# A change to a kernel

A Trainium2 kernel in Tile. Each change is traced through the code before it is run; then its result is given, and at the end why.

## The inputs

From the reference program:

~~~python
D_MODEL = 1024
BATCH = 1
SEQ = 512
DEPTH = 2
GRID_W = 64
CTX_LEN = 256
HEAD_DIM = 128
ROPE_THETA = 10000.0
EPS = 1e-6
NEG_INF = -1e30
RET_HEADS = 4
RET_DK = HEAD_DIM
RET_DV = HEAD_DIM
RET_WIDTH = RET_HEADS * RET_DV
RET_CHUNK = 128
ATT_Q_HEADS = 4
ATT_KV_HEADS = 2
ATT_GROUP = ATT_Q_HEADS // ATT_KV_HEADS
ATT_WIDTH = ATT_Q_HEADS * HEAD_DIM
ATT_KV_WIDTH = ATT_KV_HEADS * HEAD_DIM
WINDOW = 128
ATT_BLOCK = 128
EVEN_SPLITS = (RET_WIDTH, 2 * RET_WIDTH, 3 * RET_WIDTH, 4 * RET_WIDTH, 4 * RET_WIDTH + ATT_WIDTH, 4 * RET_WIDTH + ATT_WIDTH + ATT_KV_WIDTH)
EVEN_IN = 4 * RET_WIDTH + ATT_WIDTH + 2 * ATT_KV_WIDTH
EVEN_OUT = RET_WIDTH + ATT_WIDTH
HG_DK = 128
HG_HEADS = D_MODEL // HG_DK
HG_DV = D_MODEL // HG_HEADS
HG_FWIDTH = HG_HEADS * HG_DK
HG_VWIDTH = HG_HEADS * HG_DV
HG_CHUNK = 16
ODD_SPLITS = (HG_FWIDTH, 2 * HG_FWIDTH, 3 * HG_FWIDTH, 3 * HG_FWIDTH + HG_VWIDTH)
ODD_IN = 3 * HG_FWIDTH + 2 * HG_VWIDTH
MOE_GROUPS = 4
MOE_TOP_K = 2
~~~

The reference program's inputs, by name, type and shape:

~~~text
x: float32 [1, 512, 1024]
c: float32 [1, 1024]
ctx: float32 [1, 256, 1024]
c_ctx: float32 [1024]
ada_w: float32 [2, 1024, 6144]
ada_b: float32 [2, 6144]
norm_w: float32 [2, 2, 1024]
final_norm_w: float32 [1024]
ev_w_in: float32 [1, 1024, 3072]
ev_w_out: float32 [1, 1024, 1024]
ret_decay_raw: float32 [1, 2, 4]
att_sink: float32 [1, 4]
od_w_in: float32 [1, 1024, 5120]
od_w_out: float32 [1, 1024, 1024]
hg_lb_logits: float32 [2, 1024]
hg_norm_w: float32 [1, 128]
moe_wg: float32 [2, 1024, 4]
moe_bg: float32 [2, 4]
moe_we: float32 [2, 4, 1024, 8]
moe_be: float32 [2, 4, 8]
moe_w1: float32 [2, 32, 1024, 512]
moe_w3: float32 [2, 32, 1024, 512]
moe_w2: float32 [2, 32, 512, 1024]
~~~

## The kernel

This version passes the check below. Parts that the changes do not touch are left out, as marked.

~~~python
import math
from contextlib import ExitStack
import numpy as np
import concourse.bass as bass
import concourse.tile as tile
from concourse import mybir
F32 = mybir.dt.float32
F16 = mybir.dt.float16
BF = mybir.dt.bfloat16
I32 = mybir.dt.int32
AF = mybir.ActivationFunctionType
ALU = mybir.AluOpType
AX = mybir.AxisListType
PSUM = bass.MemoryType.PSUM
DRAM = bass.MemoryType.DRAM
D = 1024
NCTX = 256
NX = 512
NT = 768
SCALE = 128 ** -0.5
EPS = 1e-6
NE = 32
CAP = 96
NOV = 16
NCOL = NE + NOV
NF = 8
BIG = 1.0e6
WS = 2.0 ** 10
HS = 2.0 ** 5
YS = (2.0 ** 4, 2.0 ** 2)
UN = 1.0 / (WS * HS)
QS = 2.0 ** 4
PS = 2.0 ** 10
CONST_COLS = {}
def const_arrays():
    out = {}
    def put(group, name, a):
        a = np.asarray(a, np.float32)
        parts = out.setdefault(group, [])
        CONST_COLS[name] = (group, sum(p.shape[1] for p in parts), a.shape[1])
        parts.append(a)
    p = np.arange(128)
    rows = lambda a: np.tile(np.asarray(a)[None, :], (128, 1))
# ... lines 44 to 52 left out
    col = np.tile(np.arange(64, dtype=np.float32), 8)
# ... lines 54 to 69 left out
CONSTS = const_arrays()
class Pinned:
    def __init__(s, tc, eng):
        s.tc, s.eng = tc, eng
    def __getattr__(s, name):
        return lambda *a, **k: s.tc.keep_in_program_order(getattr(s.eng, name)(*a, **k))
class Kern:
    def __init__(s, ctx, tc, A):
        s.tc, s.nc, s.A, s.ctx = tc, tc.nc, A, ctx
        s.dbg = {k[4:]: v for k, v in A.items() if k.startswith("dbg_")}
        s.tog = 0
    def dump(s, name, view_out, tile_ap):
        if name in s.dbg:
            s.nc.gpsimd.dma_start(view_out(s.dbg[name]), tile_ap)
    def copy(s, out, in_, scale=None):
        s.tog ^= 1
        if s.tog:
            s.nc.scalar.activation(out, in_, AF.Copy, scale=1.0 if scale is None else scale)
        elif scale is None:
            s.nc.vector.tensor_copy(out, in_)
        else:
            s.nc.vector.tensor_scalar(out, in_, scale, None, op0=ALU.mult)
    def pool(s, name, bufs=1, side=None, psum=False):
        kw = dict(space=PSUM) if psum else {}
        return s.tc.tile_pool(name=name, bufs=bufs, side=side, reuse_waits="tile", **kw)
    def wtile(s, name):
        s.wn += 1
        r = s.rings[s.wn % len(s.rings)]
        return r.tile([128, 2048], F32, tag="w", name=name)
    def wload(s, views, shape, name="w", raw=None):
        t = s.wtile(name) if raw is None else raw
        if len(shape) == 1:
            v = t[:, :shape[0]]
# ... lines 103 to 111 left out
    def wsplit(s, views, shape, pool, name="ws", raw=None, v=None, late=False):
# ... lines 113 to 115 left out
        hi = pool.tile([128, 2048], F16, tag=name + "h", name=name + "h").rearrange("p (a b) -> p a b", a=a)
        lo = pool.tile([128, 2048], F16, tag=name + "l", name=name + "l").rearrange("p (a b) -> p a b", a=a)
# ... lines 118 to 124 left out
    def mm(s, ps, lhsT, rhs, first, last):
        return s.nc.tensor.matmul(ps, lhsT, rhs, start=first, stop=last)
    def pace(s, ins, after, wait=True):
        cl = mybir.DependencyClass.Sync if wait else mybir.DependencyClass.NoSync
        s.tc.add_manual_dep(ins.ins, after.ins.name, mybir.DependencyInfo(cl, mybir.DependencyReason.DATA), reason="pace")
    def mm3(s, ps, L, R, f, first, last):
        fl, fr = f
        s.mm(ps, fl(L[0]), fr(R[0]), first, False)
        s.mm(ps, fl(L[0]), fr(R[1]), False, False)
        return s.mm(ps, fl(L[1]), fr(R[0]), False, last)
    def build(s):
        nc, tc, A, ctx = s.nc, s.tc, s.A, s.ctx
        s.const = ctx.enter_context(s.pool("const"))
        s.rings = [ctx.enter_context(s.pool("ring", bufs=4, side="right"))]
        s.wn = 0
        s.dram = ctx.enter_context(tc.tile_pool(name="dram", bufs=1, space=DRAM))
        s.small = ctx.enter_context(s.pool("small", bufs=3))
        s.xres = s.dram.tile([NT, D], F32, name="xres")
        s.xmid = [s.dram.tile([NT, D], F32, name=f"xmid{i}") for i in range(2)]
        s.h2d = [s.dram.tile([NT, D], F32, name=f"h2d{i}") for i in range(2)]
        s.yd = [s.dram.tile([2 * NT, D], F32, name=f"yd{i}") for i in range(2)]
        s.modd = [[s.dram.tile([8, 512], F32, name=f"modd{l}_{g}") for g in range(3)] for l in range(2)]
# ... lines 147 to 153 left out
    def cload(s, group, pool, q):
        n = CONSTS[group].shape[1]
        t = pool.tile([128, n], F32, name="c" + group)
        q.dma_start(t, s.A[group])
        for k, (g, o, w) in CONST_COLS.items():
            if g == group:
                s.C[k] = t[:, o:o + w]
    def consts(s, ps):
# ... lines 162 to 164 left out
        s.mhalf = s.const.tile([128, 8], F32, name="mhalf")
        nc.gpsimd.memset(s.mhalf, -0.5)
        rows = s.adap.tile([128, 128], F32, name="vrows")
# ... lines 168 to 176 left out
        s.vfm = s.const.tile([128, 128], F32, name="vfm")
        t = ps.tile([128, 512], F32, tag="g", name="vps")
        nc.tensor.transpose(t[:, :128], rows, s.ident)
        nc.vector.tensor_copy(s.vfm, t[:, :128])
        s.cT = s.adap.tile([128, 8, 2, 16], F32, name="cT")
        sc = s.adap.tile([128, 16], F32, name="silc")
# ... lines 183 to 186 left out
    def ada(s, l, g, ps):
        nc, A = s.nc, s.A
        def rows(dst, src, n):
            for j in range(n):
                nc.gpsimd.dma_start(dst[32 * j:32 * j + 32], src[:, j * 512:(j + 1) * 512].to_broadcast([32, 512]))
        ab = s.adap.tile([128, 512], F32, name="adab")
        rows(ab, A["ada_b"][l:l + 1, 2048 * g:2048 * g + 2048], 4)
        if g == 2:
            nb = s.adap.tile([128, 512], F32, name="adan")
            rows(nb, A["norm_w"][l, 1:2], 2)
        pt = ps.tile([128, 512], F32, tag="a", name="adaps")
# ... lines 198 to 203 left out
        m = s.adap.tile([128, 512], F32, name="modr")
        nc.vector.tensor_tensor(m, pt, ab, op=ALU.add)
        if g == 0:
            t = ps.tile([128, 512], F32, tag="a", name="modt")
            for cb in range(4):
                nc.tensor.transpose(t[:, cb * 128:(cb + 1) * 128], m[:, cb * 128:(cb + 1) * 128], s.ident)
            fm = s.const.tile([128, 2, 2, 8], F32, name=f"modfm{l}")
            tv = t.rearrange("p (cb part j r) -> p part j cb r", cb=4, part=2, j=2)
            nw = s.small.tile([128, 8], F32, name="nwh", bufs=1)
# ... lines 213 to 220 left out
        else:
# ... lines 222 to 224 left out
            t = ps.tile([128, 512], F32, tag="a", name="modt")
# ... lines 226 to 228 left out
            s.modr[l][g] = s.const.tile([128, 2 - l, 8], F32, name=f"modr{l}{g}")
# ... lines 230 to 232 left out
    def ada_half(s, hf, ps):
        nc, A = s.nc, s.A
        ab = s.adap.tile([128, 512], F32, tag=("adab", "adan")[hf], name="adah")
# ... lines 236 to 239 left out
        pt = ps.tile([128, 512], F32, tag="a", name="adaps")
        src = A["ada_w"][0, :, :2048].rearrange("(q k p) (a b n) -> q b p k a n", k=2, p=128, a=2, b=2)
        for q in range(4):
            w = s.wtile("adaw").rearrange("p (k a n) -> p k a n", k=2, a=2)
            for k in range(2):
                nc.sync.dma_start(w[:, k], src[q, hf, :, k])
# ... lines 246 to 250 left out
        m = s.adap.tile([128, 512], F32, tag="modr", name="modh")
        nc.vector.tensor_tensor(m, pt, ab, op=ALU.add)
        t = ps.tile([128, 512], F32, tag="a", name="modt")
        for cb in range(4):
            s.ada_end = nc.tensor.transpose(t[:, cb * 128:(cb + 1) * 128], m[:, cb * 128:(cb + 1) * 128], s.ident)
        if hf == 0:
            s.modfm[0] = s.const.tile([128, 2, 2, 8], F32, name="modfm0")
            s.nwh = s.small.tile([128, 8], F32, name="nwh", bufs=1)
# ... lines 259 to 261 left out
        u = s.small.tile([128, 2, 4, 2], F32, name="adau", bufs=2)
# ... lines 263 to 269 left out
    def ada_steps(s, ps, groups):
        for l, g in groups:
            yield from s.ada(l, g, ps)
    def mod_bc(s, l, part, st, pool, tag, q=None):
        t = pool.tile([128, D], F32, tag=tag, name=tag, bufs=1)
        g, pp = divmod(part, 2)
        src = s.modd[l][g].rearrange("(j st) n -> st j n", st=2)[st:st + 1, 2 * pp:2 * pp + 2]
        (q or s.nc.gpsimd).dma_start(t.rearrange("p (j n) -> p j n", j=2), src.to_broadcast([128, 2, 512]))
        return t
    def rstd(s, xt, junk, eng=None):
        nc = s.nc
        ss = s.small.tile([128, 1], F32, name="ss", bufs=4)
        nc.scalar.activation(junk, xt, AF.Square, accum_out=ss)
        v = s.small.tile([128, 1], F32, name="vv", bufs=4)
        (eng or nc.vector).tensor_scalar(v, ss, 1.0 / D, EPS, op0=ALU.mult, op1=ALU.add)
        r = s.small.tile([128, 1], F32, name="rr", bufs=4)
        nc.gpsimd.tensor_tensor(r, v, s.mhalf[:, 0:1], op=ALU.pow)
        return r
    def transpose8(s, dst, src, ps, tag):
        for hf in range(2):
            t = ps.tile([128, 512], F32, tag=tag, name="tp")
            for c in range(4):
                k = hf * 4 + c
                s.nc.tensor.transpose(t[:, c * 128:(c + 1) * 128], src[:, k * 128:(k + 1) * 128], s.ident)
            s.copy(dst(hf), t.rearrange("p (c n) -> p c n", c=4))
    def modulate(s, l, xn, hT, ks):
        nc = s.nc
        fm = s.modfm[l]
        for st, c0, c1 in ((0, NCTX, NT), (1, 0, NCTX)):
            for k in ks:
                sc, sh = fm[:, 1, st, k:k + 1], fm[:, 0, st, k:k + 1]
                nc.scalar.activation(hT[0][:, k, c0:c1], xn[:, k, c0:c1], AF.Identity, scale=sc, bias=sh)
                nc.vector.tensor_scalar(xn[:, k, c0:c1], xn[:, k, c0:c1], sc, sh, op0=ALU.mult, op1=ALU.add)
                nc.vector.tensor_tensor(hT[1][:, k, c0:c1], xn[:, k, c0:c1], hT[0][:, k, c0:c1], op=ALU.subtract)
    def halves(s, pool, shape, name, bufs=1):
        return [pool.tile(shape, F16, tag=name + x, name=name + x, bufs=bufs) for x in "hl"]
    def split_to(s, dst, src, scale):
        s.nc.scalar.activation(dst[0], src, AF.Copy, scale=scale)
        s.nc.vector.scalar_tensor_tensor(dst[1], src, scale, dst[0], op0=ALU.mult, op1=ALU.subtract)
    def proj_fm(s, ps, w, c0, hT, t0, t1):
        p = ps.tile([128, 512], F32, tag="g", name="px")[:, :t1 - t0]
        for k in range(8):
            s.mm3(p, w, hT, (lambda a: a[:, k, c0:c0 + 128], lambda a: a[:, k, t0:t1]), k == 0, k == 7)
        return p
    def proj_tm(s, ps, hT, t, ws, n):
        p = ps.tile([128, 512], F32, tag="g", name="pv")[:, :n]
        m = 8 // len(ws)
        for k in range(8):
            s.mm3(p, hT, ws[k // m], (lambda a: a[:, k, t * 128:(t + 1) * 128], lambda a: a[:, k % m]), k == 0, k == 7)
        return p
    def even(s):
        nc, tc, A = s.nc, s.tc, s.A
        with ExitStack() as es:
            pa = es.enter_context(s.pool("ev"))
            mid, es2 = ExitStack(), ExitStack()
            psp = es.enter_context(s.pool("evps", psum=True))
            class PS:
                def tile(_, shape, dt, tag, name):
                    return psp.tile(shape, dt, tag=tag, name=name, bufs={"g": 2, "s": 3, "t": 1, "o": 1, "a": 1}[tag])
# ... lines 329 to 332 left out
            proj = ExitStack()
            pwo = es2.enter_context(s.pool("evwo", side="right"))
            hT = s.halves(proj.enter_context(s.pool("evH", side="right")), [128, 8, NT], "hT")
            pw = mid.enter_context(s.pool("evwt", bufs=2))
            stage = ExitStack()
            st_ = stage.enter_context(s.pool("evstage", bufs=2))
            xnT = st_.tile([128, 8, NT], F32, name="xnT", bufs=1)
# ... lines 340 to 344 left out
            def x_tile(i, t):
                xt = st_.tile([128, D], F32, name="xt", bufs=5)
                nc.sync.dma_start(xt, s.src_rows(0, t))
                r = s.rstd(xt, junk[:, i * D:(i + 1) * D])
                nc.vector.tensor_scalar(xt, xt, r, None, op0=ALU.mult)
                s.transpose8(lambda hf: xnT[:, hf * 4:hf * 4 + 4, t * 128:(t + 1) * 128], xt, ps, "s")
# ... lines 351 to 366 left out
            sink = s.const.tile([128, 2, 4], F32, name="sink")
            nc.sync.dma_start(sink[:, 0], A["att_sink"].to_broadcast([128, 4]))
            lg = s.const.tile([128, 8], F32, name="lg")
# ... lines 370 to 373 left out
            def rope(dst, px):
                rot = wk.tile([128, 512], F32, name="rot")
                for q in range(4):
                    o = q ^ 1
                    nc.scalar.activation(rot[32 * q:32 * q + 32], px[32 * o:32 * o + 32], AF.Copy)
                nc.vector.tensor_tensor(rot, rot, s.C["ropes"], op=ALU.mult)
                t1 = wk.tile([128, 512], F32, name="t1")
                nc.vector.tensor_tensor(t1, px, s.C["ropec"], op=ALU.mult)
                nc.vector.tensor_tensor(t1, t1, rot, op=ALU.add)
                s.split_to(dst, t1, 1.0)
            def roped(w, c0, dst):
                rope([x[:, NCTX:] for x in dst], s.proj_fm(ps, w, c0, hT, NCTX, NT))
                s.split_to([x[:, :NCTX] for x in dst], s.proj_fm(ps, w, c0, hT, 0, NCTX), UN * QS)
# ... lines 387 to 404 left out
            lgx = s.const.tile([128, 3, 4], F32, name="lgx")
# ... lines 406 to 408 left out
            dl = ph.tile([128, 896], F32, name="dl")
# ... lines 410 to 416 left out
            for h in range(4):
# ... lines 418 to 428 left out
                gt = wk.tile([128, 1280], F32, tag="gt", name="gt")
# ... lines 430 to 434 left out
                if h == 3:
                    proj.close()
                    pool = es2.enter_context(s.pool("evwo2", side="right"))
                    wo[0][0] = s.wsplit(None, [4, 512], pool, "wo00", v=s.wo_load(wov, 0, 0))
                    raws = [s.wo_load(wov, a, 1) for a in range(2)]
                    def last():
                        wo[1] = [s.wsplit(None, [4, 512], pool, f"wo{a}1", v=raws[a], late=True) for a in range(2)]
# ... lines 442 to 446 left out
    def attend(s, g, b, aq, ak, av, y, sink, wk, ps):
# ... lines 448 to 450 left out
        mx = s.small.tile([128, 2, 2], F32, name="amx")
        sb = wk.tile([128, 2, 640], F32, tag="A", name="asb")
        pc = ps.tile([128, 512], F32, tag="s", name="spc")
        for hh in range(2):
            qb = lambda a: a[:, hh, b * 128:(b + 1) * 128]
            s.mm3(pc[:, hh * 256:hh * 256 + 256], aq, ak, (qb, lambda a: a[:, g, :NCTX]), True, True)
            if nl:
                sp = ps.tile([128, 512], F32, tag="s", name="sp")
# ... lines 459 to 466 left out
        ng = s.small.tile([128, 2], F32, name="ang")
        sc = SCALE / QS ** 2
        nc.vector.scalar_tensor_tensor(ng, mx[:, :, 1], -sc, sink[:, 1, 2 * g:2 * g + 2], op0=ALU.mult, op1=ALU.min)
        es = s.small.tile([128, 2], F32, name="aes")
        nc.vector.tensor_tensor(es, ng, sink[:, 0, 2 * g:2 * g + 2], op=ALU.add)
        nc.scalar.activation(es, es, AF.Exp)
        sm = s.small.tile([128, 2, 2], F32, name="asm")
        n = nl * 128 + 256
# ... lines 475 to 480 left out
        den = s.small.tile([128, 2], F32, name="aden")
        nc.vector.tensor_tensor(den, sm[:, :, 1], es, op=ALU.add)
        if nl:
            nc.vector.tensor_tensor(den, den, sm[:, :, 0], op=ALU.add)
# ... lines 485 to 488 left out
        pt = wk.tile([128, 2, 5, 256], F16, tag="gt", name="apt")
        pt = [pt[:, 0], pt[:, 1]]
        for i0 in range(0, len(kbs), 2):
            m_ = min(2, len(kbs) - i0)
            tp = ps.tile([128, 512], F32, tag="t", name="atp")
# ... lines 494 to 498 left out
        o = ps.tile([128, 512], F32, tag="o", name="ao")
# ... lines 500 to 503 left out
    def retain(s, h, qk, v, gt, y, lg, lgx, dl, wk, ps, step, last):
        nc = s.nc
        strips = wk.tile([128, 1536], F32, tag="A", name="strips")
# ... lines 507 to 513 left out
        e1 = wk.tile([128, 2, 128], F32, name="e1", bufs=1)
# ... lines 515 to 522 left out
        for ctx_, q0, n, tiles, tag in ((0, NCTX, NX, (0, 1, 2, 3, 4, 5), "o"), (1, 0, NCTX, (0, 1), "t")):
            o = ps.tile([128, 512], F32, tag=tag, name="ro")[:, :n]
            for i, J in enumerate(tiles):
                sp = ps.tile([128, 512], F32, tag="s", name="rs")[:, :n]
# ... lines 527 to 532 left out
                a = wk.tile([128, 512], F32, name="t1")[:, :n]
                nc.vector.scalar_tensor_tensor(a, sp, SCALE / QS, d, op0=ALU.mult, op1=ALU.mult)
                a2 = [x[:, :n] for x in s.halves(wk, [128, 512], "ra", bufs=3)]
                s.split_to(a2, a, 1.0)
                s.mm3(o, v, a2, (lambda x: x[:, J, h * 128:(h + 1) * 128], lambda x: x), i == 0, i == len(tiles) - 1)
                if i % 2:
                    step()
            sq = wk.tile([128, 512], F32, name="t1")[:, :n]
            nc.scalar.activation(sq, o, AF.Square, scale=QS ** -2)
            ms = ps.tile([128, 512], F32, tag="s", name="rms")[:, :n]
# ... lines 543 to 547 left out
        for _, _, _, sq in parts:
            nc.scalar.activation(sq, sq, AF.Ln)
        for q0, n, o, sq in parts:
            nc.scalar.activation(sq, sq, AF.Exp, scale=-0.5)
            t = wk.tile([128, 512], F32, name="rot")[:, :n]
# ... lines 553 to 555 left out
    def src_rows(s, l, t):
        A = s.A
        if l == 0:
            return A["ctx"][0, t * 128:(t + 1) * 128] if t < 2 else A["x"][0, (t - 2) * 128:(t - 1) * 128]
        return s.xres[t * 128:(t + 1) * 128]
    def wo_load(s, w_out, a, b):
        wv = w_out.rearrange("(k p) n -> p k n", p=128)
        return s.wload(wv[:, a * 4:a * 4 + 4, b * 512:(b + 1) * 512], [4, 512])
    def route_prep(s, l, streams, ps, tag):
        nc, V = s.nc, s.nc.vector
        t = s.wtile("wgt")
        wge, q = [t[:, 288 * i:288 * i + 288].rearrange("p (k n) -> p k n", k=8) for i in range(2)]
        bge, red = t[:, 576:612], t[:, 612:648]
# ... lines 569 to 571 left out
        for st in streams:
            V.tensor_tensor(q, wge, s.modr[l][1][:, st][:, :, None].to_broadcast([128, 8, 36]), op=ALU.mult)
            V.tensor_reduce(red, q.rearrange("p k n -> p n k"), axis=AX.X, op=ALU.add)
            lb = ps.tile([128, 512], F32, tag=tag, name="lb")[:, :36]
            s.mm(lb, s.C["ones"], red, True, True)
            s.bgm[st] = s.const.tile([128, 36], F32, tag="bgm", name="bgm", bufs=2)
            V.scalar_tensor_tensor(s.bgm[st], lb, 128.0, bge, op0=ALU.mult, op1=ALU.add)
    def mix_out(s, l, y, yc0, wo, tiles, ks, ps, tags):
        nc, tc, A = s.nc, s.tc, s.A
        T = len(tiles)
        un = 1.0 / (WS * YS[l])
        with ExitStack() as es:
            R = s.route_state(l, T)
            with ExitStack() as es2:
# ... lines 586 to 588 left out
                wge = bp.tile([128, 8, 36], F32, name="wge")
# ... lines 590 to 592 left out
                for j, (n, b) in enumerate(order):
                    t = tiles[n]
                    i, c0, st = t - (6 - T), t * 128 - yc0, int(t < 2)
                    if b == 0:
                        if n == 0 or st != int(tiles[n - 1] < 2):
                            m2, m4, m3 = [s.mod_bc(l, part, st, bp, f"m{part}") for part in (2, 4, 3)]
                        xrs[n] = wk.tile([128, D], F32, name="oxr")
# ... lines 600 to 603 left out
                    p = ps.tile([128, 512], F32, tag=tags["po"][j % 3], name="po")
# ... lines 605 to 614 left out
                    xT = wk.tile([128, 8, 128], F32, name="oxT", bufs=1)
                    for hf in range(2):
                        tp = ps.tile([128, 512], F32, tag=tags["tp"], name="tp")
# ... lines 618 to 621 left out
                    lp = ps.tile([128, 512], F32, tag=tags["lp"], name="lp")
                    for k in range(8):
                        s.mm(lp[:, :36], xT[:, k], wge[:, k], k == 0, k == 7)
                    r = s.rstd(xr, wk.tile([128, D], BF, tag="r12", name="ojk", bufs=1))
                    h2 = wk.tile([128, D], F32, name="oh2", bufs=1)
                    nc.vector.scalar_tensor_tensor(h2, xr, r, m4, op0=ALU.mult, op1=ALU.mult)
                    hp = wk.tile([128, D], F32, name="ohp", bufs=1)
# ... lines 629 to 633 left out
    def route_state(s, l, T):
        nc = s.nc
        c = lambda shape, nm, dt=F32: s.const.tile(shape, dt, tag=nm, name=f"{nm}{l}")
        R = dict(l=l, T=T, oh=c([128, T, 2, 32], "roh"), pos=c([128, T, 2], "rpos"), gate=c([128, T, 2], "rgate"),
                 cb=c([128, 2 * T + 1, 32], "rcb", BF), tab=[])
        nc.gpsimd.memset(R["cb"][:, T], 0.0)
        if l == 0:
            s.tri = s.const.tile([128, 2, 128], BF, name="tri")
            nc.gpsimd.tensor_tensor(s.tri[:, 0], s.C["ltri"], s.ident, op=ALU.subtract)
            nc.gpsimd.memset(s.tri[:, 1], 1.0)
        s.R = R
        return R
    def route_tile(s, R, m, i, lp, r, bgm, wk, ps):
        nc, V, C = s.nc, s.nc.vector, s.C
        T = R["T"]
        oh, pos, gate, cb = R["oh"][:, i], R["pos"][:, i], R["gate"][:, i], R["cb"]
        n = [0]
        def tl(shape, dt=F32, bufs=2):
            n[0] += 1
            return wk.tile(shape, dt, name=f"r{n[0]}", bufs=bufs)
        L = tl([128, 36])
        V.scalar_tensor_tensor(L, lp[:, :36], r, bgm, op0=ALU.mult, op1=ALU.add)
        G, E = L[:, 0:4], L[:, 4:36]
# ... lines 657 to 676 left out
        pp = ps.tile([128, 512], F32, tag=R["tags"]["lp"], name="pp")[:, :32]
# ... lines 678 to 698 left out
        if m == 0:
            R["ps"] = [ps.tile([128, 512], F32, tag=t, name="tab" + t)[:, :96] for t in R["tags"]["tab"]]
# ... lines 701 to 705 left out
    def table(s, R, tp, g, n, wk, name):
# ... lines 707 to 709 left out
        z = wk.tile([128, 2, n], F32, tag="r8" if name == "m" else "tz" + name, name="tz" + name, bufs=2 if name == "m" else 1)
        V.tensor_scalar(z, tv[:, 0:2], 0.0, BIG, op0=ALU.is_equal, op1=ALU.mult)
        u = wk.tile([128, 2, n], F32, tag="r8" if name == "m" else "tu" + name, name="tu" + name, bufs=2 if name == "m" else 1)
        V.tensor_scalar(u, tv[:, 0:2], mul, s.C[half], op0=ALU.mult, op1=ALU.add)
        ix = s.const.tile([128, 2, n], I32, name=f"ix{name}{g}{R['l']}")
        V.tensor_tensor(ix, u, z, op=ALU.add)
        gt = s.const.tile([128, n], F32, name=f"gt{name}{g}{R['l']}")
        nc.scalar.activation(gt, tv[:, 2], AF.Copy)
        return ix, gt
    def tables(s, R, ps, wk):
        R["tab"] = [s.table(R, R["ps"][g], g, 32, wk, "m") for g in range(2)]
        T = R["T"]
        pp = ps.tile([128, 512], F32, tag=R["tags"]["lp"], name="cnt")[:, :32]
        s.mm(pp, s.tri[:, 1], R["cb"][:, 2 * T], True, True)
        R["tot"] = s.const.tile([128, 32], F32, tag="tot", name=f"tot{R['l']}")
        s.nc.vector.tensor_copy(R["tot"], pp)
        R["fl"] = s.const.tile([128, 32], I32, tag="fl", name=f"fl{R['l']}")
        s.nc.vector.tensor_scalar(R["fl"], R["tot"], 64.0, None, op0=ALU.is_gt)
    def overflow(s, R, mp, bank):
        nc, C = s.nc, s.C
        V = Pinned(s.tc, s.nc.vector)
        T, l = R["T"], R["l"]
        J = 2 * T
        n = [0]
        def tl(shape, dt=F32):
            n[0] += 1
            return mp.tile(shape, dt, name=f"o{n[0]}")
        def tt(o, a, b, op):
            V.tensor_tensor(o, a, b, op=op)
# ... lines 739 to 745 left out
        slot = tl([128, J])
# ... lines 747 to 761 left out
        oi = s.const.tile([128, NOV + 1], I32, name=f"oi{l}")
# ... lines 763 to 778 left out
            tt(rhs[:, :, i], o16, tv[:, :, i:i + 1].to_broadcast([128, J, NOV]), ALU.mult)
        gf = R["gate"].rearrange("p t k -> p (t k)")
        tt(rhs[:, :, 2], o16, gf[:, :, None].to_broadcast([128, J, NOV]), ALU.mult)
        R["otab"] = []
        for g, nm in enumerate(("p64", "p32")):
            sl = mp.tile([128, J, 128], F32, name="osl")
            tt(sl, C[nm][:, None, :].to_broadcast([128, J, 128]), slot[:, :, None].to_broadcast([128, J, 128]), ALU.is_equal)
            tp = bank[:, 128 + 128 * g:128 + 128 * g + 3 * NOV]
            for j in range(J):
                i = s.mm(tp, sl[:, j], rhs[:, j].rearrange("p a b -> p (a b)"), j == 0, j == J - 1)
                if j == 0:
                    s.tc.keep_in_program_order(i)
            R["otab"].append(s.table(R, tp, g, NOV, mp, f"o{g}"))
        R["oi"] = oi
    def moe(s, l):
        nc, tc, A = s.nc, s.tc, s.A
        ntok = (6, 4)[l] * 128
        w1 = A["moe_w1"][l].rearrange("e (p k) n -> e p k n", p=128)
        w3 = A["moe_w3"][l].rearrange("e (p k) n -> e p k n", p=128)
        w2 = A["moe_w2"][l].rearrange("e (k p) n -> e p k n", p=128)
        hv = [s.h2d[l][:ntok].rearrange("t (h n) -> (t h) n", h=m) for m in (2, 4)]
        yv = [s.yd[l][:2 * ntok].rearrange("t (h n) -> (t h) n", h=m) for m in (2, 4)]
        with ExitStack() as es:
            rb = es.enter_context(s.pool(f"ringb{l}", bufs=(2, 3)[l], side="right"))
            ra = es.enter_context(s.pool(f"ringa{l}", bufs=(4, 3)[l], side="right"))
            rc = es.enter_context(s.pool(f"ringc{l}", side="right"))
            ring = [ra] * (4, 3)[l] + [rb] * (2, 3)[l] + [rc]
            mp = es.enter_context(s.pool(f"moe{l}"))
            wk = es.enter_context(s.pool(f"moew{l}", bufs=2))
            pst = es.enter_context(s.pool(f"moet{l}", bufs=2, psum=True))
            psa = es.enter_context(s.pool(f"moea{l}", bufs=3, psum=True))
            pso = es.enter_context(s.pool(f"moeo{l}", psum=True))
            psy = es.enter_context(s.pool(f"moey{l}", bufs=2, psum=True))
            NG = 4
            hg = []
            for i in range(NG):
                a = mp.tile([128, 512], F32, name=f"hga{i}")
                b = mp.tile([128, 256], F32, name=f"hgb{i}")
                nc.gpsimd.memset(a, 0.0)
                nc.gpsimd.memset(b, 0.0)
                hg.append((a, b))
            scat, turn, chain, gathers = [], [0], [], []
            ahead = [-1, -1, -2, -2] + [[0, 0, 1, 1, 2, 2, 3, 3, 5, 5, 5, 5], [0, 0, 0, 1, 1, 1, 3, 3, 3, 3, 3, 3]][l]
            def columns(e):
                return [(ix[:, 0, e:e + 1], ix[:, 1, e:e + 1], gt[:, e:e + 1]) for ix, gt in s.R["tab"]]
            def gather(e, cols):
                for g, m in ((0, 2), (1, 4)):
                    i = nc.gpsimd.indirect_dma_start(
                        out=hg[e % NG][g], out_offset=None, in_=hv[g],
                        in_offset=bass.IndirectOffsetOnAxis(ap=cols[g][0], axis=0),
                        bounds_check=ntok * m - 1, oob_is_err=False)
                    if e in (0, 1):
                        tc.keep_in_program_order(i)
                    gathers.append(i)
            def scatter(yt, cols, g):
                m = (2, 4)[g]
                i = nc.gpsimd.indirect_dma_start(
                    out=yv[g], out_offset=bass.IndirectOffsetOnAxis(ap=cols[g][1], axis=0),
                    in_=yt, in_offset=None, bounds_check=2 * ntok * m - 1, oob_is_err=False)
                for j in (scat if len(scat) < 2 * NE else scat[:2 * NE - 2] + scat[2 * NE:]):
                    tc.declare_no_dep(i.ins, j.ins, reason="other rows")
                scat.append(i)
            def at(wv, e, k0, k1):
                if isinstance(e, int):
                    return wv[e, :, k0:k1]
                return wv[bass.ds(e, 1), :, k0:k1].rearrange("a p k n -> (a p) k n")
            def wdma(e, dst, src):
                x = nc.sync.dma_start(dst, src)
                if isinstance(e, int):
                    if chain:
                        s.pace(x, chain[-1], False)
                    if len(chain) < len(ahead):
                        if ahead[len(chain)] >= 0:
                            s.pace(x, s.marks[ahead[len(chain)]])
                        elif ahead[len(chain)] == -2:
                            s.pace(x, s.oxr1, True)
                    elif len(chain) < len(ahead) + 2:
                        s.pace(x, gathers[3])
                    chain.append(x)
            def load13(e):
                r = []
                for a in range(2):
                    t = ring[turn[0] % 7].tile([128, 2, 4, 512], F32, name="mw")
                    turn[0] += 1
                    for i, wv in enumerate((w1, w3)):
                        wdma(e, t[:, i], at(wv, e, 4 * a, 4 * a + 4))
                    r.append(t)
                return r
            def load2(e):
                r = [s.wtile("mw").rearrange("p (a b) -> p a b", a=2) for _ in range(2)]
                for a in range(2):
                    wdma(e, r[a], at(w2, e, 2 * a, 2 * a + 2))
                return r
            def xpose(e, g):
                n = (4, 2)[g]
                x = wk.tile([128, n, 128], F32, name="xa" if g == 0 else "xb")
                t = pst.tile([128, 512], F32, tag="t", name="xt")
                for c in range(n):
                    i = nc.tensor.transpose(t[:, c * 128:(c + 1) * 128], hg[e % NG][g][:, c * 128:(c + 1) * 128], s.ident)
                    if e < 2:
                        tc.keep_in_program_order(i)
                v = t[:, :n * 128].rearrange("p (c n) -> p c n", c=n)
                if g == 0:
                    nc.scalar.activation(x, v, AF.Copy)
                else:
                    nc.vector.tensor_copy(x, v)
                return x
            zero = mp.tile([128, 256], BF, name="zero")
            nc.gpsimd.memset(zero, 0.0)
            def when(e, work, out):
                with tc.If(flag[e] > 0) as c:
                    work()
                with c.Else():
                    s.mm(out[:, :256], zero[:, :128], zero, True, True)
            def up_a(w, x):
                pa = psa.tile([128, 512], F32, tag="a", name="pa")
                for k in range(8):
                    wt = w[k // 4][:, :, k % 4]
                    for h in range(2):
                        s.mm(pa[64 * h:64 * h + 64], x[:, k % 4, 64 * (k // 4):64 * (k // 4) + 64],
                             wt[:, :, h * 256:h * 256 + 256], k == 0, k == 7)
                return pa
            def up_b(pb, w, x):
                for k in range(8):
                    wt = w[k // 4][:, :, k % 4]
                    for q in range(4):
                        s.mm(pb[32 * q:32 * q + 32, :256], x[:, k % 2, 32 * (k // 2):32 * (k // 2) + 32],
                             wt[:, :, q * 128:q * 128 + 128], k == 0, k == 7)
            def gate(g, p, c0, n):
                nc.scalar.activation(g[:, c0:c0 + n], p[:, :n], AF.Silu)
                nc.vector.tensor_tensor(g[:, c0:c0 + n], g[:, c0:c0 + n], p[:, n:2 * n], op=ALU.mult)
            def gxpose(g):
                t = pst.tile([128, 512], F32, tag="t", name="gt")
                for c in range(3):
                    nc.tensor.transpose(t[:, c * 128:(c + 1) * 128], g[:, c * 128:(c + 1) * 128], s.ident)
                gT = wk.tile([128, 384], F32, name="gT")
                nc.vector.tensor_copy(gT, t[:, :384])
                return gT
            def down_a(w, gT, cols):
                ya = psy.tile([128, 512], F32, tag="y", name="ya")
# ... lines 919 to 923 left out
                sa = wk.tile([128, 512], F32, name="sa")
# ... lines 925 to 929 left out
            def down_b(yb, w, gT):
                for f in range(4):
                    wt = w[f // 2][:, f % 2]
                    for q in range(4):
                        s.mm(yb[32 * q:32 * q + 32, :256], gT[:, 256 + 32 * f:288 + 32 * f], wt[:, q * 256:q * 256 + 256], f == 0, f == 3)
            def tail_b(yb, cols):
                sb = wk.tile([128, 256], F32, name="sb")
                if l == 0:
                    nc.vector.tensor_scalar(sb, yb[:, :256], cols[1][2], None, op0=ALU.mult)
                else:
                    nc.vector.scalar_tensor_tensor(sb, yb[:, :256], cols[1][2], m5b, op0=ALU.mult, op1=ALU.mult)
                scatter(sb, cols, 1)
            pbt = lambda: psa.tile([128, 512], F32, tag="a", name="pb")
            ybt = lambda: psy.tile([128, 512], F32, tag="y", name="yb")
            flag = {}
            def load_flags(e):
                ins, v = nc.values_load_multi_w_load_instructions(
                    s.R["fl"][0:1, e:e + NF], engines=[mybir.EngineType.PE], min_val=0, max_val=1,
                    skip_runtime_bounds_check_because="the result of a comparison")
                if e:
                    for i in ins:
                        tc.keep_in_program_order(i)
                flag.update({e + i: x for i, x in enumerate(v)})
            gather(0, columns(0))
            gather(1, columns(1))
            if l == 1:
                m5a, m5b = mp.tile([128, 512], F32, name="m5a"), mp.tile([128, 256], F32, name="m5b")
                for t, m in ((m5a, 2), (m5b, 4)):
                    n = D // m
                    for i in range(m):
                        src = s.modd[1][2][4 + 2 * (i * n // 512):5 + 2 * (i * n // 512), i * n % 512:i * n % 512 + n]
                        s.pace(nc.gpsimd.dma_start(t[128 // m * i:128 // m * (i + 1)], src.to_broadcast([128 // m, n])), gathers[3], False)
            w2t = [load2(0), load2(1)]
            w13 = [load13(0), load13(1), load13(2)]
            xs = {0: [xpose(0, 0), xpose(0, 1)]}
            g, pb, yb, gT = {}, {}, {}, {}
            for e in range(NE + 1):
# ... lines 967 to 978 left out
                    pa = up_a(w13[e], xs[e][0])
                if e:
                    gT[e - 1] = gxpose(g[e - 1])
                if e + 1 < NE:
                    xs[e + 1] = [xpose(e + 1, 0), xpose(e + 1, 1)]
                if e < NE:
                    g[e] = wk.tile([128, 384], F32, name="gg")
                    gate(g[e], pa, 0, 256)
                if e > 1:
                    tail_b(yb[e - 2], columns(e - 2))
                if e:
                    down_a(w2t[e - 1], gT[e - 1], columns(e - 1))
                if e < NE:
                    pb[e] = pbt()
                    when(e, lambda: up_b(pb[e], w13[e], xs[e][1]), pb[e])
                if e:
                    yb[e - 1] = ybt()
                    when(e - 1, lambda: down_b(yb[e - 1], w2t[e - 1], gT[e - 1]), yb[e - 1])
                if e == 20:
                    s.overflow(s.R, mp, pso.tile([128, 512], F32, name="ov"))
                if e == 27:
                    nov = nc.values_load(s.R["oi"][0:1, NOV:NOV + 1], min_val=0, max_val=NOV)
            tail_b(yb[NE - 1], columns(NE - 1))
            if l == 1:
                big = lambda pool: pool.tile([128, 2, 4, 512], F32, name="mw").rearrange("p a b c -> p (a b c)")
                fin = s.final_load(big(rb), big(rb))
            else:
                s.vraw = s.vload(0)
            with tc.For_i(0, nov, 1) as o:
                cols = []
                for ix, gt in s.R["otab"]:
                    c = wk.tile([128, 2], I32, name="ocol")
                    nc.vector.tensor_copy(c[:, 0:1], ix[:, 0, bass.ds(o, 1)])
                    nc.vector.tensor_copy(c[:, 1:2], ix[:, 1, bass.ds(o, 1)])
                    g = wk.tile([128, 1], F32, name="ogate")
                    nc.vector.tensor_copy(g, gt[:, bass.ds(o, 1)])
                    cols.append((c[:, 0:1], c[:, 1:2], g))
                e = nc.values_load(s.R["oi"][0:1, bass.ds(o, 1)], engines=[mybir.EngineType.SP], min_val=0, max_val=NE - 1)
                gather(NE, cols)
                w, wd = load13(e), load2(e)
                pa = up_a(w, xpose(NE, 0))
                xb, p = xpose(NE, 1), pbt()
                up_b(p, w, xb)
                gg = wk.tile([128, 384], F32, name="gg")
                gate(gg, pa, 0, 256)
                gate(gg, p, 256, 128)
                t = gxpose(gg)
                down_a(wd, t, cols)
                p = ybt()
                down_b(p, wd, t)
                tail_b(p, cols)
            if l == 1:
                s.final(fin, big(ra), big(ra), big(rb))
    def combine_load(s, l, t, wk, ntok):
        nc = s.nc
        r = [wk.tile([128, D], F32, name=n, bufs=b) for n, b in (("cxm", 3), ("cy0", 3), ("cy1", 3))]
        x = t if l == 0 else t + 2
        nc.sync.dma_start(r[1], s.yd[l][t * 128:(t + 1) * 128])
        nc.sync.dma_start(r[2], s.yd[l][ntok + t * 128:ntok + (t + 1) * 128])
        nc.sync.dma_start(r[0], s.xmid[l][x * 128:(x + 1) * 128])
        return r
    def combine(s, tiles, m5=None, eng=None, pin=False):
        nc = s.nc
        xm, y0, y1 = tiles
        i = (eng or nc.gpsimd).tensor_tensor(y0, y0, y1, op=ALU.add)
        if pin:
            s.tc.keep_in_program_order(i)
        if m5 is not None:
            i = nc.vector.tensor_tensor(y0, y0, m5, op=ALU.mult)
            if pin:
                s.tc.keep_in_program_order(i)
        nc.vector.tensor_tensor(y0, y0, xm, op=ALU.add)
        return y0
    def vload(s, b):
        win = s.A["od_w_in"][0].rearrange("(k p) n -> p k n", p=128)
        return [s.wload(win[:, 4 * a:4 * a + 4, 3072 + 512 * b:3584 + 512 * b], [4, 512]) for a in range(2)]
    def odd(s):
        nc, tc, A = s.nc, s.tc, s.A
        V = nc.vector
        with ExitStack() as es:
            pa = es.enter_context(s.pool("od"))
            mid, es2, proj = ExitStack(), ExitStack(), ExitStack()
            psp = es.enter_context(s.pool("odps", psum=True))
            class PS:
                def tile(_, shape, dt, tag, name):
                    return psp.tile(shape, dt, tag=tag, name=name, bufs={"g": 3, "s": 2, "t": 2, "o": 1}[tag])
            ps = PS()
            y = s.halves(pa, [128, 8, NX], "oyT")
            pw = es2.enter_context(s.pool("odwt", bufs=4, side="right"))
            hT = s.halves(proj.enter_context(s.pool("odH", side="right")), [128, 8, NT], "hT")
            win = A["od_w_in"][0].rearrange("(k p) n -> p k n", p=128)
            ph = mid.enter_context(s.pool("odh"))
            v = ph.tile([128, 6, D], F32, name="ov")
            fm = s.modfm[1]
            with s.pool("odstage", bufs=2) as st_:
# ... lines 1074 to 1082 left out
                for t in range(6):
# ... lines 1084 to 1089 left out
                    xn = st_.tile([128, D], F32, name="xn")
                    r = s.rstd(xt, xn)
                    nc.scalar.activation(xn, xt, AF.Copy, scale=r)
                    for hf in range(2):
                        tp = ps.tile([128, 512], F32, tag="t", name="tp")
# ... lines 1095 to 1097 left out
                        h32 = st_.tile([128, 4, 128], F32, name="h32")
# ... lines 1099 to 1107 left out
            lb = ph.tile([128, 7, 8], F32, name="lb")
# ... lines 1109 to 1119 left out
            rst = ph.tile([128, 6, 128], F32, name="rst")
# ... lines 1121 to 1123 left out
            for h in range(8):
                def wpair(c0, c1):
                    return s.wsplit([win[:, :, c + h * 128:c + h * 128 + 128] for c in (c0, c1)], [8, 256], pw)
# ... lines 1127 to 1133 left out
                sg = wk.tile([128, 2, NT], F32, name="sig", bufs=2)
# ... lines 1135 to 1137 left out
                gs = wk.tile([128, NX], F32, name="gs", bufs=2)
# ... lines 1139 to 1141 left out
                q = wk.tile([128, NX], F32, name="q", bufs=2)
                V.tensor_scalar(q, s.proj_fm(ps, wq, 0, hT, NCTX, NT), UN, None, op0=ALU.mult)
                if h == 7:
                    proj.close()
                    pool = es2.enter_context(s.pool("odwo", side="right"))
                    raws = [s.wo_load(wov, a, 1) for a in range(2)]
                    def last():
                        wo[1] = [s.wsplit(None, [4, 512], pool, f"wo{a}1", v=raws[a], late=True) for a in range(2)]
# ... lines 1150 to 1153 left out
    def hgrn(s, h, q, sg, gs, v, y, lb, wk, ps, last):
        nc = s.nc
        V = nc.vector
        R2 = range(2)
        lf = wk.tile([128, 2, NT], F32, tag="lk", name="lf")
# ... lines 1159 to 1161 left out
        a = wk.tile([128, 2, NT], F32, name="a")
# ... lines 1163 to 1165 left out
        kp = wk.tile([128, 2, NT], F32, tag="lk", name="kp")
        ge = wk.tile([128, 2, 6], F32, name="ge", bufs=2)
# ... lines 1168 to 1177 left out
        qp = wk.tile([128, 2, NX], F32, name="qp")
        nc.scalar.activation(qp, al, AF.Exp)
        V.tensor_tensor(qp, qp, q2, op=ALU.mult)
        eq = wk.tile([128, 2, 1024], F32, name="eq")
        ek = wk.tile([128, 2, 1024], F32, name="ek")
        def sides(d, n):
            hn = n // 2
            return (slice(hn, n), slice(0, hn), hn - 1) if d == 0 else (slice(0, hn), slice(hn, n), hn)
# ... lines 1186 to 1210 left out
        sps = [ps.tile([128, 512], F32, tag="s", name="hs") for d in R2]
# ... lines 1212 to 1227 left out
        for d in R2:
            sp = sps[d]
            am = wk.tile([128, 4, 128], F32, tag="am", name="am", bufs=2)
# ... lines 1231 to 1233 left out
            kt = wk.tile([128, 5, 128], F32, name="kt", bufs=1)
            for i0, m in ((0, 4), (4, 1)):
                tp = ps.tile([128, 512], F32, tag="t", name="ktp")
# ... lines 1237 to 1240 left out
            S = wk.tile([128, 5, 128], F32, name="S", bufs=2)
            for i in range(5):
                t = order[i]
                u = ps.tile([128, 512], F32, tag="t", name="u")[:, :128]
# ... lines 1245 to 1253 left out
        o = ps.tile([128, 512], F32, tag="o", name="ho")
# ... lines 1255 to 1259 left out
        sq = wk.tile([128, 512], F32, tag="am", name="hsq", bufs=2)
        nc.scalar.activation(sq, o, AF.Square)
        ms = ps.tile([128, 512], F32, tag="s", name="hms")
# ... lines 1263 to 1268 left out
        s.split_to([x[:, h] for x in y], gs, 0.5 * UN * YS[1])
    def final_load(s, a, b):
        q = s.nc.sync
        xm = a.rearrange("p (t d) -> p t d", t=4)
        for t in range(4):
            q.dma_start(xm[:, t], s.xmid[1][(t + 2) * 128:(t + 3) * 128])
        fw = b[:, D:2 * D]
        q.dma_start(fw, s.A["final_norm_w"].rearrange("(a d) -> a d", a=1).to_broadcast([128, D]))
        return xm, fw
    def final(s, fin, a, b, c):
        nc = s.nc
        xm, fw = fin
        y0, y1, o = [x.rearrange("p (t d) -> p t d", t=4) for x in (a, b, c)]
        yv = s.yd[1][:2 * NX].rearrange("(k t p) d -> k p t d", k=2, p=128)
        for k, y in ((0, y0), (1, y1)):
            for t in range(4):
                nc.sync.dma_start(y[:, t], yv[k, :, t])
        for t in range(4):
            (nc.gpsimd if t % 2 else nc.vector).tensor_tensor(y0[:, t], y0[:, t], xm[:, t], op=ALU.add)
        rs = []
        for t in range(4):
            nc.vector.tensor_tensor(y0[:, t], y0[:, t], y1[:, t], op=ALU.add)
            rs.append(s.rstd(y0[:, t], o[:, t], nc.gpsimd))
        for t in range(4):
            nc.vector.scalar_tensor_tensor(o[:, t], y0[:, t], rs[t], fw, op0=ALU.mult, op1=ALU.mult)
            nc.sync.dma_start(s.A["out"][0, t * 128:(t + 1) * 128], o[:, t])
def body(tc, A):
    with ExitStack() as ctx:
        Kern(ctx, tc, A).build()
_INS = ['x', 'c', 'ctx', 'c_ctx', 'ada_w', 'ada_b', 'norm_w', 'final_norm_w', 'ev_w_in', 'ev_w_out', 'ret_decay_raw',
        'att_sink', 'od_w_in', 'od_w_out', 'hg_lb_logits', 'hg_norm_w',
        'moe_w1', 'moe_w3', 'moe_w2']
def layouts(inputs):
    we = np.asarray(inputs["moe_we"]).transpose(0, 2, 1, 3).reshape(2, D, 32)
    wge = np.concatenate([np.asarray(inputs["moe_wg"]), we], 2).reshape(2, 8, 128, 36).transpose(0, 2, 1, 3)
    bge = np.concatenate([np.asarray(inputs["moe_bg"]), np.asarray(inputs["moe_be"]).reshape(2, 32)], 1)
    return {**CONSTS, "wge": np.ascontiguousarray(wge), "bge": np.ascontiguousarray(bge)}
def kernel(**inputs):
# ... lines 1307 to 1313 left out
    for k, a in arrays.items():
        A[k[3:]] = nc.dram_tensor(k, a.shape, mybir.dt.from_np(a.dtype), kind="ExternalInput").ap()
    A["out"] = nc.dram_tensor("out0", (1, NX, D), F32, kind="ExternalOutput").ap()
# ... lines 1317 to 1321 left out
~~~

## The check

Each version is built for the chip and then run in the instruction-level simulator with its race detector on. The run must end, and the outputs must be finite and agree with the reference within bounds. A version can fail by a data race, a semaphore race, a deadlock, NaN or inf, wrong values, a read of memory that it has not written, or a refusal by the build. The simulator fills memory that was never written with NaN and refuses most reads of bytes that still belong to an earlier tile. Tile gives a tile its slot at its first write; tiles of one tag take their slots in the order in which the code first writes them, while other ready work may be reordered; a deadlock over slots is found when the kernel is built.

## Change 1, to the kernel above

~~~diff
--- before.py
+++ after.py
@@ -801,8 +801,8 @@
         with ExitStack() as es:
             rb = es.enter_context(s.pool(f"ringb{l}", bufs=(2, 3)[l], side="right"))
             ra = es.enter_context(s.pool(f"ringa{l}", bufs=(4, 3)[l], side="right"))
-            rc = es.enter_context(s.pool(f"ringc{l}", side="right"))
-            ring = [ra] * (4, 3)[l] + [rb] * (2, 3)[l] + [rc]
+            rc = es.enter_context(s.pool(f"ringc{l}", bufs=2, side="right"))
+            ring = [ra] * (4, 3)[l] + [rb] * (2, 3)[l]
             mp = es.enter_context(s.pool(f"moe{l}"))
             wk = es.enter_context(s.pool(f"moew{l}", bufs=2))
             pst = es.enter_context(s.pool(f"moet{l}", bufs=2, psum=True))
@@ -817,7 +817,7 @@
                 nc.gpsimd.memset(a, 0.0)
                 nc.gpsimd.memset(b, 0.0)
                 hg.append((a, b))
-            scat, turn, chain, gathers = [], [0], [], []
+            scat, turn, chain, gathers = [], [0, 0], [], []
             ahead = [-1, -1, -2, -2] + [[0, 0, 1, 1, 2, 2, 3, 3, 5, 5, 5, 5], [0, 0, 0, 1, 1, 1, 3, 3, 3, 3, 3, 3]][l]
             def columns(e):
                 return [(ix[:, 0, e:e + 1], ix[:, 1, e:e + 1], gt[:, e:e + 1]) for ix, gt in s.R["tab"]]
@@ -858,14 +858,16 @@
             def load13(e):
                 r = []
                 for a in range(2):
-                    t = ring[turn[0] % 7].tile([128, 2, 4, 512], F32, name="mw")
+                    t = ring[turn[0] % 6].tile([128, 2, 4, 512], F32, name="mw")
                     turn[0] += 1
                     for i, wv in enumerate((w1, w3)):
                         wdma(e, t[:, i], at(wv, e, 4 * a, 4 * a + 4))
                     r.append(t)
                 return r
             def load2(e):
-                r = [s.wtile("mw").rearrange("p (a b) -> p a b", a=2) for _ in range(2)]
+                r = [(rc if turn[1] % 3 == 2 else s.rings[0]).tile([128, 2048], F32, tag="w", name="mw").rearrange("p (a b) -> p a b", a=2)
+                     for _ in range(2)]
+                turn[1] += 1
                 for a in range(2):
                     wdma(e, r[a], at(w2, e, 2 * a, 2 * a + 2))
                 return r
~~~

### Trace

1. The hunks in order.
 - Pool `ringc{l}` gets `bufs=2`, and `ring` loses its `rc` entry.
 - `turn` becomes `[0, 0]`.
 - `load13` indexes `turn[0] % 6`.
 - `load2` bypasses `wtile`. It takes two `[128, 2048]` F32 tiles, tag "w", from `rc` when `turn[1] % 3 == 2`, otherwise from `s.rings[0]`.

2. Space. Old `rc` held one `[128, 2, 4, 512]` F32 tile, 4096 x 4 = 16384 bytes per partition. New `rc` holds 2 x 2048 x 4 = 16384 bytes. The growth is 0 bytes. No `mw` tile of the big shape now goes to `rc`.

3. Shapes and names. The rearrange `"p (a b) -> p a b", a=2` gives `[128, 2, 1024]` from 2048 columns, as before. `at(w2, e, 2 * a, 2 * a + 2)` supplies two rows of 1024 into `r[a]`. `turn` is bound before `load2(0)` runs. `s.wn` no longer advances here; it only selects among rings, and the one printed list has length 1. The left-out lines of `build` are not guessed at.

4. Up-projection slots, unrolled. `load13(0..2)` takes turns 0 to 5, which is the whole ring. For l=0 that is four `ra` and two `rb`; for l=1, three and three. Expert 3 takes turns 6 and 7, indices 0 and 1, which held expert 0. Expert 16 takes turns 32 and 33, indices 2 and 3. Expert 31 takes 62 and 63, indices 2 and 3. Does losing the seventh slot strand a load? Loads come as whole experts of two tiles, so seven slots also held only three full experts. If a load waited for readers behind an `If`, a fourth expert would have needed eight. The append lines are left out, but a three-expert window fits both counts.

5. Down-projection slots. Experts 0 and 1 fill the four slots of `s.rings[0]`, 2 fills `rc`, 3 and 4 return to the ring, 5 to `rc`. Expert 3 follows the readers of 0, expert 5 those of 2. Expert 31 has 31 % 3 = 1, so it is in the ring. Three experts fit where two did, so these waits loosen.

6. The chain. `chain` still receives four `load2` DMAs, then twelve from `load13`, matching the 16 entries of `ahead`. The next two are paced on `gathers[3]`. DMA order and sources are unchanged. `load2(2)` in `rc` reads weights that nobody writes.

7. Overflow loop, l=0. `turn[0]` is 64 and 64 % 6 = 4, so the two tiles are indices 4 and 5, both `rb`, with two slots. `turn[1]` is 32 and 32 % 3 = 2, so `load2` uses `rc`. `s.vload(0)` holds two ring tiles across the loop; the loop no longer needs that ring. This closes.

8. Overflow loop, l=1. Indices 4 and 5 are again `rb`, with three slots; previously 64 % 7 = 1 gave `ra`, `ra`. But `fin = s.final_load(big(rb), big(rb))` was written before the loop and is read in `s.final` after it. One `rb` slot remains for `w[0]` and `w[1]`. Can `w[1]` get in?

9. `w[0]` is read by `up_a` and `up_b` at k = 0 to 3, `w[1]` at k = 4 to 7. In strict PE program order `up_a` at k = 4 needs `w[1]`, while `up_b` at k = 3 still needs `w[0]`, which would be a cycle. The order is not pinned: `e` is a register value, `wdma` adds no pace, and `xpose(NE, ...)` pins nothing because `e < 2` is false. `up_b` at k = 0 to 3 needs only `xb`, `p` and `w[0]`. `xb` comes from the gather, a transpose and a copy, and `p` has one of three `psa` slots beside `pa`. So this work is ready while `up_a` at k = 4 is not, and ready work may be reordered. Then `w[0]` is released, `w[1]` loads, and both groups finish.

10. Does the interleaving harm sums? `pa` and `p` are separate PSUM tiles, hence separate banks. The Trainium skill's PSUM page confines the clearing by a first matmul to the bank and quadrants it writes. Each group keeps k order, so its values survive. The loop is then slower but sound.

11. After the loop, `final` takes two `ra` slots and one `rb`. The loop's tiles are released, so one `rb` slot is available beside the two of `fin`.

12. Weighing. No unordered access, unwritten read or size growth was found. The riskiest access is the first write of `w[1]` into `rb` at l=1, with one free slot. It is closed by `wt = w[k // 4][:, :, k % 4]` in `up_b`, whose first four steps can run early. Should the scheduler keep the two groups in code order, a slot deadlock at build would come first. The forecast is a pass, with that doubt.

Verdict before the run: it passes the check (chance of passing: 57 in 100).

### Result

The version deadlocked.

~~~text
DeadlockException: Deadlock detected!
Tile mw_17380 (needed by I-17342, BassTileLoopBlock from kernel.py::1009) is waiting for a slot of tag 'mw' (without tag= or offset=, a tile's tag is its name) of pool 'ringb1' (bufs=3); only 2 of that tag's slots are held (by mw_17335, mw_17336), but this control-flow block can't start until as many are free as its body uses.
If the tiles on a line above must be live at the same time, raise bufs= for their tag or give some of them another tag.
  line 1319, in kernel: with tile.TileContext(nc) as tc:
~~~

## Trying a fix

The message says that the loop block needs its slots of tag `mw` in `ringb1` free before it starts, while `mw_17335` and `mw_17336` hold two of `bufs=3`. At l=1 those are the two `big(rb)` tiles of `final_load`, kept until `s.final`. Step 8 counts the one slot left; the reordering in step 9 cannot help, since the block has not started. After 32 experts `turn[0]` is 64, and `turn[0] % 6` gives indices 4 and 5, both `rb`. The old 64 % 7 gave 1 and 2, both `ra`. The modulus line sets the fault off. A repair has to take the loop's two tiles from `ra`. Resetting the turn before the loop does so without moving any unrolled load or adding bytes.

~~~diff
--- before.py
+++ after.py
@@ -1007,4 +1007,5 @@
             else:
                 s.vraw = s.vload(0)
+            turn[0] = 0
             with tc.For_i(0, nov, 1) as o:
                 cols = []
~~~

Indices 0 and 1 are `ra` in both layers, with four and three slots and no tile held across the loop, so the block can start. `turn[1]` is 32, so `load2` takes both free `rc` slots. Afterwards `final` finds two `ra` slots and the third `rb`. No byte is added. The remaining risk is a fault hidden behind the deadlock, such as in the new use of `rc`; it looks small. Chance of passing: 89 in 100.

The patched version passed the check.

The pass confirms that the loop block can start once its two up-projection tiles come from `ra`, and that no second fault was hidden behind the deadlock in this check; the patched version was not run on a chip. The patch cures the fault. The sentence of the try that a repair "has to take the loop's two tiles from `ra`" is too strict: one tile from `ra` and one from `rb` would also fit the count, since `rb` had one free slot. The patch adds no ordering edge and keeps the ring of six and the use of `rc`. It gives up only the `rb` slots for the overflow loop's up-projection loads, at l=0 too.

## Why change 1 failed

The rule comes from the message: here the loop block starts only when as many slots are free as its body uses, so for each tag of a pool the slots held across the loop by tiles that the body does not use and the slots that the body uses have to fit in `bufs` together. Before the change, 64 % 7 = 1 and 65 % 7 = 2 both chose `ra`, so `fin` in `rb` did not compete with the loop.

On a chip. The build stops while the instructions are being ordered, so no program exists and nothing reaches a chip.

The trace in hindsight. Step 8 found the right pool, tiles and single spare slot. Step 9 went wrong: it took up the question of step 8, whether `w[1]` can get in, and answered that "ready work may be reordered". That treats the slots of a `tc.For_i` body as granted one by one after the loop starts, for which the trace had no support. No order of matmuls inside the body matters before the block can start.

The printed code already showed the warning sign: two tiles live from before the loop to after it and two in the body, 2 + 2 = 4 against three slots.

Step 12 is false in the same way: it makes the deadlock depend on `up_a` and `up_b` staying in code order. Step 10 closes with "The loop is then slower but sound", which rests on step 9 and falls with it. Step 11 counts slots after a loop that could never start. The deciding counts in steps 7 and 8 hold on recount.

To carry over. When a ring's length or modulus changes, recompute which pool each load inside a later control-flow block, such as a `tc.For_i`, falls in. For each tag of each pool, add the slots that the body uses to those held across the block by other tiles; the sum must fit `bufs`.
